# A change to a kernel

A Trainium2 kernel in raw Bass. Each change is traced through the code before it is run; then its result is given, and at the end why.

## The inputs

From the reference program:

~~~python
D_MODEL = 1024
BATCH = 1
SEQ = 512
DEPTH = 2
N_MIXERS = 2
N_SSD_LAYERS = (DEPTH + 1) // 2
N_HGRN_LAYERS = DEPTH // 2
SSD_EXPAND = 2
SSD_D_INNER = SSD_EXPAND * D_MODEL
SSD_HEAD_DIM = 64
SSD_N_HEADS = SSD_D_INNER // SSD_HEAD_DIM
SSD_N_GROUPS = 4
SSD_HEADS_PER_GROUP = SSD_N_HEADS // SSD_N_GROUPS
SSD_D_STATE = 128
SSD_CONV_WIDTH = 4
SSD_CHUNK = 128
SSD_BC_DIM = SSD_N_GROUPS * SSD_D_STATE
SSD_CONV_DIM = SSD_D_INNER + 2 * SSD_BC_DIM
SSD_IN_DIM = SSD_D_INNER + SSD_CONV_DIM + SSD_N_HEADS
HGRN_EXPAND = 128
HGRN_N_HEADS = D_MODEL // HGRN_EXPAND
HGRN_HEAD_V = D_MODEL // HGRN_N_HEADS
HGRN_CHUNK = 64
HGRN_IN_DIM = 4 * D_MODEL
D_FF = 4 * D_MODEL
PLE_DIM = 256
DEEPNORM_ALPHA = (2.0 * DEPTH) ** 0.25
DEEPNORM_BETA = (8.0 * DEPTH) ** -0.25
LN_EPS = 1e-5
RMS_EPS = 1e-5
DEPTH_2 = 1
CHUNK = 64
N_META = 16
Q_BLOCK = 128
N_PAD = Q_BLOCK - N_META
PREFIX = N_PAD + N_META
MIX_WIDTH = D_MODEL
RET_HEADS = 4
RET_DV = (MIX_WIDTH // 2) // RET_HEADS
def setup_inputs(seed=0):
    out = dict(first_inputs(seed))
    for name, value in second_inputs(seed + 1).items():
        if name != "x":
            out[name + "_2"] = value
    return out
def setup_inputs(seed=0):
    import zlib
    import numpy as np
    out = dict(_drawn_inputs(seed))
    spreads = {}
    factors = {'ssd_conv_b': 4.973,
     'ssd_d': 8.0,
     'ssd_norm_w': 7.175,
     'hgrn_norm_w': 8.0,
     'attn_norm_g_2': 3.463,
     'ret_norm_g_2': 7.634,
     'ffn_norm_g_2': 11.973,
     'conv_b_2': 33.252,
     'final_norm_g_2': 22.717}
    for name, (base, spread) in spreads.items():
        noise = np.random.default_rng([zlib.crc32(name.encode()), seed]).standard_normal(out[name].shape)
        drawn = base * np.exp(spread * noise) if base else spread * noise
        out[name] = __import__('jax').numpy.asarray(drawn.astype(out[name].dtype))
    for name, factor in factors.items():
        out[name] = (out[name] * factor).astype(out[name].dtype)
    return out
~~~

## The kernel

This version passes the check below. Parts that the changes do not touch are left out, as marked.

~~~python
from contextlib import ExitStack, contextmanager
import concourse.bass as bass
import numpy as np
from concourse import mybir
from concourse.alu_op_type import AluOpType as ALU
F32 = mybir.dt.float32
F32R = mybir.dt.float32r
U32 = mybir.dt.uint32
ACT = mybir.ActivationFunctionType
AX = mybir.AxisListType
P = 128
D = 1024
KD = D // P
T = 512
NCH = T // P
# ... lines 16 to 23 left out
DI = 2048
HEADS = 32
# ... lines 26 to 29 left out
F2T = FF2 // P
LEVELS = (64, 32, 16, 8, 4, 2, 1)
PROWS = (120, 109, 88)
N_PAR = 15
# ... lines 34 to 40 left out
LN_LO = 4
# ... lines 42 to 45 left out
CA_IDENT, CA_TRI, CA_ONES, CA_MASK = 0, P, 2 * P, 3 * P
# ... lines 47 to 72 left out
    plan, ends, at, chunk, left = {}, [], 0, 0, 0
# ... lines 74 to 93 left out
    def add(self, k=1):
        self.n += k
# ... lines 96 to 109 left out
        self.eng, self.sem, self.at = eng, sem, Count()
# ... lines 111 to 113 left out
    def wait(self, back=0):
# ... lines 115 to 123 left out
def consts_b():
# ... lines 125 to 139 left out
    half = 32
# ... lines 141 to 144 left out
def two_blocks(nc, x, p, ssd_w_in, ssd_conv_w, ssd_conv_b, ssd_dt_bias, ssd_a_log, ssd_d, ssd_norm_w,
               ssd_w_out, hgrn_w_in, hgrn_norm_w, hgrn_w_out, ln_g, ln_b, mlp_w1, mlp_w2,
               ple_w_proj, ple_w_gate, meta_tokens, attn_norm_g, w_in_2, forget_b, ret_norm_g,
               w_out_2, ffn_norm_g, w_up, conv_w_2, conv_b_2, w_down, final_norm_g,
               const_a, const_b, out):
    ctx = ExitStack()
    with ctx:
        def sb(name, shape, dt=F32, where=ctx):
            return where.enter_context(nc.sbuf_tensor(name, shape, dt))
        def sem(name):
            return ctx.enter_context(nc.semaphore(name))
        raw = sb("raw", [P, 2, 2048])
        w_hi = sb("w_hi", [P, 2, 2048], F32R)
        w_lo = sb("w_lo", [P, 2, 2048], F32R)
        res = sb("res", [P, KD, L2])
        ident_tri = sb("consts", [P, CA_MASK])
        pcol = sb("pcol", [P, 3, P])
        ident = ident_tri[:, CA_IDENT:CA_IDENT + P]
        tri = ident_tri[:, CA_TRI:CA_TRI + P]
        ones = ident_tri[:, CA_ONES:CA_ONES + P]
        b_hi = sb("b_hi", [P, KD, L2], F32R)
# ... lines 166 to 172 stand in the diff
        def col1(base, k):
            return pcol[:, 1, base + k:base + k + 1]
        C_NW, C_LG, C_LB, C_HN, C_AN, C_FN, C_FIN, C_RN = 0, 16, 48, 80, 81, 89, 97, 105
        dtp = small[:, 0:128].rearrange("p (c h) -> p c h", c=NCH)
        dap = small[:, 128:256].rearrange("p (c h) -> p c h", c=NCH)
        csp = sb("csp", [P, NCH, HEADS])
        dtep = sb("dtep", [P, NCH, HEADS])
        cdp = sb("cdp", [P, NCH, HEADS])
        bias32 = small[:, 256:288]
        nega = small[:, 288:320]
        dcol = small[:, 320:336]
        d32 = sb("d32", [P, HEADS])
        cst = sb("cst", [P, T], F32R)
        pick = sb("pick", [4 * HEADS, HEADS], F32R)
# ... lines 187 to 190 left out
        a_hi = sb("a_hi", [P, KD, L2], F32R, one)
        a_lo = sb("a_lo", [P, KD, L2], F32R, one)
        xc = sb("xc", [P, KD, L2], F32, one)
# ... lines 194 to 209 left out
        xtok = sb("xtok", [P, NCH, D], F32, start)
        wdt = sb("wdt", [P, KD, HEADS], F32, start)
        prow = sb("prow", [P, 3, P], F32, start)
# ... lines 213 to 274 left out
        mix.close()
        one.close()
        ps = ctx.enter_context(nc.psum_tensor("ps", [P, 8, 512], F32))
        bank = [ps[:, i, :] for i in range(8)]
        cs_bank = (bank[4], bank[5], bank[3])
# ... lines 280 to 285 stand in the diff
        free_act, free_dve = sem("free_act"), sem("free_dve")
        xc_ready, ahi_ready, alo_ready, res_ready = (sem("xc_ready"), sem("ahi_ready"),
                                                     sem("alo_ready"), sem("res_ready"))
        bhi_ready, blo_ready = sem("bhi_ready"), sem("blo_ready")
        act_own, dve_own = sem("act_own"), sem("dve_own")
        sum_ready, h_ready, alo_dve = sem("sum_ready"), sem("h_ready"), sem("alo_dve")
        mean_done, ln_xc, ln_sq, sq_used, rstd_ready = (sem("mean_done"), sem("ln_xc"), sem("ln_sq"),
                                                        sem("sq_used"), sem("rstd_ready"))
        pcol_done, pcol_ready = sem("pcol_done"), sem("pcol_ready")
        xt_done, dt_mm, da_ready, cs_mm, tot_mm, dt_tail = (sem("x_turned"), sem("dt_mm"), sem("da_ready"),
# ... lines 296 to 326 left out
        def hgrn_pool(pool, chunk, b_at, cut_lo):
# ... lines 328 to 331 left out
            def out_lo(h):
                pool.wait_ge(bhi_ready, b_at(1))
                nc.gpsimd.tensor_tensor(a_lo[:, h, 0:T], ho[:], a_hi[:, h, 0:T].bitcast(F32),
                                        ALU.subtract).then_inc(blo_ready, 1)
# ... lines 336 to 367 left out
        def hgrn_act(act, chunk, tile, fa, own, b_at, cut_hi):
# ... lines 369 to 373 left out
            for j in range(4):
# ... lines 375 to 378 left out
                for m in range(2):
                    act.wait_ge(tile_done, tile(1))
# ... lines 381 to 386 left out
            def forget(h):
                act.wait_ge(tile_done, t0 + (8 + 3 * h + 1))
# ... lines 389 to 396 left out
            def begin(h):
                level(h, 0)
                level(h, 1)
                act.wait_ge(tile_done, t0 + (8 + 3 * h + 2))
                nc.scalar.activation(hq[:], bank[0], ACT.Copy).then_inc(free_act, 1)
# ... lines 402 to 406 left out
            for h in range(8):
# ... lines 408 to 419 left out
                nc.scalar.activation(hkt[:, 0:3], bank[5][:, 0:3 * P].rearrange("p (c k) -> p c k", c=3),
                                     ACT.Copy).then_inc(kt_ready, 1)
                act.wait_ge(tile_done, t0 + (8 + 3 * h + 3))
                nc.scalar.activation(hvf[:], bank[2], ACT.Copy).then_inc(free_act, 1)
# ... lines 424 to 426 left out
                nc.scalar.activation(hvt[:], bank[4].rearrange("p (c v) -> p c v", c=NCH), ACT.Copy).then_inc(vt_ready, 1)
# ... lines 428 to 446 left out
                nc.scalar.activation(a_hi[:, h, 0:T], ho[:], ACT.Copy).then_inc(bhi_ready, 1)
# ... lines 448 to 454 left out
        def hgrn_dve(dve, tile, fd, own, b_at, add_to_res):
            assert fd() == FD_HGRN
            dve.wait_ge(s_mask, 16)
            dve.wait_ge(alo_ready, ALO[3] + KD)
            nc.vector.memset(hsc[:], 0.0).then_inc(sc_clear, 1)
            def forget(n):
                f = bank[1]
                dve.wait_ge(l_ready, n + 1)
                nc.vector.scalar_tensor_tensor(out=hlf[:], in0=f, scalar=0.0, in1=hlk[:], op0=ALU.min,
                                               op1=ALU.subtract).then_inc(lf_ready, 1)
# ... lines 465 to 472 left out
            def level(h, i, before=None):
# ... lines 474 to 480 left out
                nc.vector.tensor_tensor(halves_of(hdd[:, i % 4], m, True), up, ref,
                                        ALU.subtract).then_inc(dd_ready, 1)
                if before:
                    dve.wait_ge(*before)
                nc.vector.tensor_tensor(halves_of(hdd[:, i % 4], m, False), ref, low,
                                        ALU.subtract).then_inc(dd_ready, 1)
# ... lines 487 to 529 left out
        def hgrn_pe(pe, chunk, tile, fa, fd, last4, b_at, chunk_mm):
# ... lines 531 to 533 left out
            def tile_slice(n, k, b, hi, lo):
                slot, at = n % 2, UNIT * (n // 2 % 2)
                wh = w_hi[:, slot, at + k * P:at + (k + 1) * P]
                wl = w_lo[:, slot, at + k * P:at + (k + 1) * P]
# ... lines 538 to 540 left out
                if k == KD - 1:
                    last.then_inc(tile_done, 1)
                    tile.add()
            def slices():
                for n in range(24):
                    h, kind = n // 3, "fqv"[n % 3]
                    pe.wait_ge(wlo_ready, wlo0 + n)
# ... lines 548 to 556 left out
                for t in range(3):
                    pe.wait_ge(wlo_ready, wlo0 + (24 + t))
# ... lines 559 to 583 left out
            for h in range(8):
                def score(i):
# ... lines 586 to 591 left out
                    for c in range(NCH):
                        lo, up = slice(c * P, c * P + 64), slice(c * P + 64, (c + 1) * P)
# ... lines 594 to 650 left out
        s_meta, s_ff, s_constb, s_out = sem("meta_in"), sem("ff_in"), sem("const_b_in"), [sem(f"out_written{i}") for i in range(4)]
# ... lines 652 to 1151 left out
        def block2_pe(pe, chunk, tile, fa, fd, pe_turns, b_at, chunk_mm, sq_at):
# ... lines 1153 to 1178 left out
            def dense(t, slot, kt, cols, m, b, hi, lo, k0=0):
                wh = w_hi[:, slot, 0:kt * cols].rearrange("p (k n) -> p k n", k=kt)
                wl = w_lo[:, slot, 0:kt * cols].rearrange("p (k n) -> p k n", k=kt)
# ... lines 1182 to 1196 left out
            def slices():
# ... lines 1198 to 1212 left out
                for t in range(24, 40):
                    if t % 4 == 0:
                        pe.wait_ge(wlo_ready, chunk(3))
# ... lines 1216 to 1248 left out
            def turn_v(u):
# ... lines 1250 to 1256 left out
                nc.tensor.transpose(bank[6][0:META, 256:256 + P], fv[u % 2][:, 0:META], ident).then_inc(f_vt, 1)
            def turn_p(n):
# ... lines 1259 to 1274 left out
                nc.tensor.transpose(bank[6][0:rows, 0:q], fp[0:q, n % 2, 0:rows], ident[0:q, 0:q]).then_inc(f_pt, 1)
# ... lines 1276 to 1456 left out
            for s in range(2):
                for c in range(NCH):
                    if s and c >= 2:
                        pe.wait_ge(ot_ready, c - 1)
                    for k in range(4):
                        if c == 0:
                            pe.wait_ge(xc_ready, 9 * KD + 4 * s + k + 1)
# ... lines 1464 to 1468 left out
        def _(sp):
            chunk = Count()
            def load(slot, dst0, src0, dst1, src1):
                sp.wait_ge(wlo_ready, chunk(1))
                sp.dma_start(dst0, src0).then_inc(raw_in[slot], 16)
                sp.dma_start(dst1, src1).then_inc(raw_in[slot], 16)
                chunk.add()
            def load_cols(slot, w, kt, n0, n, k0=0):
                v = raw[:, slot, 0:kt * n].rearrange("p (k n) -> p k n", k=kt)
                h = kt // 2
                load(slot, v[:, 0:h], w[:, bass.ds(k0, h), bass.ds(n0, n)],
                     v[:, h:kt], w[:, bass.ds(k0 + h, kt - h), bass.ds(n0, n)])
            def load_pair(slot, w, na, nb):
                v = raw[:, slot, :].rearrange("p (k n) -> p k n", k=KD)
# ... lines 1483 to 1485 left out
            def mlp_loads(layer):
                w1, w2 = kpn(mlp_w1[layer]), kpn(mlp_w2[layer])
                with turns(sp, BLOCKS, {chunk: 8}) as b:
                    for j in range(4):
                        load_cols(j % 2, w1, KD, b * 1024 + j * 256, 256)
                    for j in range(4):
                        load_cols(j % 2, w2, KD, j * 256, 256, k0=b * KD)
            def ple_loads(layer):
                load_cols(0, kpn(ple_w_proj[layer]), 2, 0, D)
                for j in range(3):
# ... lines 1496 to 1510 stand in the diff
                    load_cols(chunk.n % 2, wo, 4, j * 512, 512, k0=g * 4)
            ssd_in(0)
            for g in range(GROUPS):
                for j in range(2):
                    load_cols(chunk.n % 2, w, KD, g * 512 + j * 256, 256)
                if g in (1, 2):
                    ssd_out(0, (g - 1,))
                elif g == 3:
# ... lines 1519 to 1526 left out
            for j in range(4):
                load_cols(j % 2, w, KD, 3 * D + j * 256, 256)
            for n in range(24):
                load_cols(n % 2, w, KD, n // 3 * P + (1, 0, 2)[n % 3] * D, P)
            for n in range(24, 32):
                load_cols(n % 2, kpn(hgrn_w_out[0]), KD, (n - 24) * P, P)
            mlp_loads(1)
            ple_loads(1)
            block2_sync(sp, chunk, load_cols, load_pair, kpn)
        @block.gpsimd
        def _(pool):
            chunk = Count()
            pub = Count()
            b_at = Count()
            nc.gpsimd.memset(lneps[:, 0:1], LN_EPS)
            nc.gpsimd.memset(lneps[:, 1:2], EPS_2)
# ... lines 1543 to 1548 stand in the diff
                for i in range(4):
                    piece = slice(at + i * q, at + (i + 1) * q)
                    last = nc.gpsimd.tensor_tensor(w_lo[:, slot, piece], raw[:, slot, i * q:(i + 1) * q],
                                                   w_hi[:, slot, piece].bitcast(F32), ALU.subtract)
                last.then_inc(wlo_ready, 1)
                chunk.add()
            def publish_lo(k):
                pool.wait_ge(ahi_ready, pub(1))
                nc.gpsimd.tensor_tensor(b_lo[:, k, 0:T], xc[:, k, 0:T], b_hi[:, k, 0:T].bitcast(F32),
                                        ALU.subtract).then_inc(alo_ready, 1)
                pub.add()
            def ln_lo(i):
                for k in range(LN_LO):
                    h = res if i % 2 else sq
                    pool.wait_ge(h_ready, i * LN_LO + (k + 1))
                    nc.gpsimd.tensor_tensor(a_lo[:, k, 0:T], h[:, k, 0:T], a_hi[:, k, 0:T].bitcast(F32),
                                            ALU.subtract).then_inc(alo_ready, 1)
                pub.add(KD)
            def ple_lo(i):
                for k in range(2):
                    pool.wait_ge(p_hi, 2 * i + (k + 1))
                    nc.gpsimd.tensor_tensor(plo[:, k], pf[:, k, :], phi[:, k].bitcast(F32), ALU.subtract).then_inc(p_lo, 1)
            def mlp_lo():
                cuts = (2048,) * 8
                with turns(pool, BLOCKS, {chunk: 8, b_at: KD}):
                    for j, n in enumerate(cuts):
                        cut_lo(j % 2, n)
                    b_at.add(KD)
            def ple_cuts(after=None):
                for j, n in enumerate((2048, 2048, 1024, 1024, 2048)):
                    cut_lo(j % 2, n)
                    if after:
                        for m in ((0,), (1, 2), (3, 4), (5,), (6, 7))[j]:
                            after(m)
            def ssd_cuts(*place):
# ... lines 1584 to 1595 stand in the diff
            def gated(g, j):
                pool.wait_ge(yv_ready, g * 4 + (j + 1))
                nc.gpsimd.tensor_tensor(xs2[g % 2][:, j], xs2[g % 2][:, j], zt[:, j], ALU.mult).then_inc(y_ready, 1)
            def ssd_lo(g):
                for j in range(4):
                    b = 4 * (g % 2) + j
                    pool.wait_ge(bhi_ready, b_at(1))
                    nc.gpsimd.tensor_tensor(b_lo[:, b, 0:T], xs2[g % 2][:, j], b_hi[:, b, 0:T].bitcast(F32),
                                            ALU.subtract).then_inc(blo_ready, 1)
# ... lines 1605 to 1648 left out
            for i in (1, 2):
                ssd_cuts("end", i)
            cut_lo(1)
# ... lines 1652 to 1656 left out
            hgrn_pool(pool, chunk, b_at, cut_lo)
            cut_lo(1)
# ... lines 1659 to 1662 left out
            ple_cuts()
            block2_pool(pool, chunk, pub, b_at, cut_lo)
        @block.scalar
        def _(act):
            chunk, tile, fa = Count(), Count(BASE), Count(BASE)
# ... lines 1668 to 1673 stand in the diff
            for src in (ssd_norm_w[0].rearrange("(t q) -> t q", q=P),
                        ln_g.rearrange("a b (t q) -> (a b t) q", q=P),
                        ln_b.rearrange("a b (t q) -> (a b t) q", q=P),
                        hgrn_norm_w, attn_norm_g[0].rearrange("(t q) -> t q", q=P),
                        ffn_norm_g[0].rearrange("(t q) -> t q", q=P),
                        final_norm_g.rearrange("(t q) -> t q", q=P),
                        ret_norm_g[0].rearrange("(t q) -> t q", q=P)):
# ... lines 1681 to 1693 stand in the diff
                nc.scalar.activation(w_hi[:, slot, at:at + n], raw[:, slot, 0:n], ACT.Copy).then_inc(whi_ready, 1)
                chunk.add()
            def half(c):
                if c.iv is None:
                    return 32 * (c.n // 2 + 1)
                assert c.per % 2 == 0
                return c.iv * (16 * c.per) + 32 * (c.n // 2 + 1)
            def publish(k):
                act.wait_ge(xc_ready, pub(1))
                nc.scalar.activation(b_hi[:, k, 0:T], xc[:, k, 0:T], ACT.Copy).then_inc(ahi_ready, 1)
                nc.scalar.activation(res[:, k, 0:T], xc[:, k, 0:T], ACT.Copy, scale=ALPHA).then_inc(res_ready, 1)
                pub.add()
            def to_res(k):
                act.wait_ge(xc_ready, pub(1))
                nc.scalar.activation(res[:, k, META:], xc[:, k, 0:T], ACT.Copy).then_inc(res_ready, 1)
                pub.add()
            def publish_ln(i, scale):
                for k in range(KD):
                    act.wait_ge(xc_ready, pub(k + 1))
                    nc.scalar.activation(a_hi[:, k, 0:T], xc[:, k, 0:T], ACT.Identity,
                                         bias=col1(C_LB, i * KD + k)).then_inc(ahi_ready, 1)
# ... lines 1715 to 1724 left out
                if scale == 1.0:
                    act.wait_ge(res_ready, RES_AT[i])
                    act.wait_ge(h_ready, (i + 1) * LN_LO)
                pub.add(KD)
            def ln_act(i):
                if i % 2 == 0:
                    cut_hi(1)
                act.wait_ge(alo_ready, ALO[(1, 2, 4, 5)[i]])
# ... lines 1733 to 1744 left out
            def mlp_act():
                with turns(act, BLOCKS, {chunk: 8, tile: 16, fa: 8, own.at: 8, b_at: KD}) as b:
                    for j in range(4):
                        for m in range(2):
                            k = 2 * j + m
                            act.wait_ge(tile_done, tile(1))
# ... lines 1751 to 1758 left out
                        cut_hi(j % 2)
                    for j in range(4):
                        tile.add(2)
                        cut_hi(j % 2)
            def p_act(i):
                for k in range(2):
                    act.wait_ge(pt_done, 2 * i + (k + 1))
                    own.did(nc.scalar.activation(pf[:, k, :], bank[p_bank[k]], ACT.Copy))
                    own.wait()
                    nc.scalar.activation(phi[:, k], bank[p_bank[k]], ACT.Copy).then_inc(p_hi, 1)
            def ple_act(after):
                tile.add(8)
                for j, n in enumerate((0, 2048, 1024, 1024, 2048)):
                    if n:
                        cut_hi(j % 2, n)
                    for m in range(2 if j < 3 else 1):
                        act.wait_ge(tile_done, tile(1))
                        m = 2 * j + m if j < 4 else 7
                        nc.scalar.activation(xc[:, m, 0:T], bank[gate_bank[m % 3]], ACT.Sigmoid).then_inc(free_act, 1)
                        fa.add()
# ... lines 1779 to 1789 stand in the diff
            for s in range(2):
                nc.scalar.activation(dcol[64 * s:64 * s + 64, :], d32[64 * s:64 * s + 64, s::2],
# ... lines 1792 to 1799 stand in the diff
            for i in range(4):
                rows = slice(HEADS * i, HEADS * (i + 1))
                nc.scalar.activation(pick[rows, :], ident[rows, rows], ACT.Copy).then_inc(pick_ready, 1)
            for i in range(2):
                nc.scalar.activation(cst[2 * HEADS:, i * 256:(i + 1) * 256], ident_tri[2 * HEADS:, 0:256], ACT.Copy,
                                     scale=0.0).then_inc(pick_ready, 1)
            def ssd_cuts(*place):
                for c, t in SSD_PLAN[place][2]:
                    tile.n = t + 1
                    if c + 2 <= 28:
                        cut_hi(c % 2)
# ... lines 1811 to 1817 left out
            nc.scalar.activation(nega, nega, ACT.Exp).then_inc(da_ready, 1)
# ... lines 1819 to 1828 left out
            def silu_z(g, i):
                t = SSD_TILES.index(("z", g, i))
                act.wait_ge(tile_done, BASE + t + 1)
# ... lines 1832 to 1847 left out
            def y_hi(g):
                for j in range(4):
                    act.wait_ge(yn_ready, g * 4 + (j + 1))
                    nc.scalar.activation(b_hi[:, 4 * (g % 2) + j, 0:T], xs2[g % 2][:, j], ACT.Copy).then_inc(bhi_ready, 1)
# ... lines 1852 to 1859 left out
            for g in range(GROUPS):
# ... lines 1861 to 1876 left out
                nc.scalar.activation(btok[:, :, :], bank[4].rearrange("p (c n) -> p c n", c=NCH),
                                     ACT.Copy).then_inc(bt_ready, 1)
                if g == 0:
                    act.wait_ge(cst_done, 1)
                    nc.scalar.activation(cst[0:2 * HEADS, :], bank[6][0:2 * HEADS, :], ACT.Copy).then_inc(cst_ready, 1)
# ... lines 1882 to 1904 left out
            def load_p(i):
                act.wait_ge(tile_done, tile())
# ... lines 1907 to 1929 left out
        def _(dve):
            tile, fd = Count(BASE), Count(BASE)
            own = Own(dve, dve_own)
            pub, b_at, ln = Count(), Count(), Count()
# ... lines 1934 to 1944 left out
            def add_to_res(n):
                for m in range(n):
                    dve.wait_ge(tile_done, tile(1))
# ... lines 1948 to 1951 left out
            def ln_dve(i):
                dve.wait_ge(alo_ready, ALO[(1, 2, 4, 5)[i]])
# ... lines 1954 to 1959 left out
                if i % 2:
                    for m in range(3):
                        dve.wait_ge(tile_done, tile(m + 1))
# ... lines 1963 to 1965 left out
                for k in range(KD):
                    nc.vector.scalar_tensor_tensor(out=xc[:, k, 0:T], in0=xc[:, k, 0:T], scalar=col1(C_LG, i * KD + k),
                                                   in1=bank[6], op0=ALU.mult, op1=ALU.mult).then_inc(xc_ready, 1)
                for k in range(LN_LO, KD):
                    dve.wait_ge(ahi_ready, pub(k + 1))
                    dve.wait_ge(xc_ready, pub(k + 1))
                    nc.vector.scalar_tensor_tensor(out=a_lo[:, k, 0:T], in0=xc[:, k, 0:T], scalar=col1(C_LB, i * KD + k),
                                                   in1=a_hi[:, k, 0:T].bitcast(F32), op0=ALU.add,
                                                   op1=ALU.subtract).then_inc(alo_dve, 1)
                pub.add(KD)
                res_at.add(KD - LN_LO if i % 2 else KD)
            def mlp_dve():
                dve.wait_ge(res_ready, res_at())
                with turns(dve, BLOCKS, {tile: 16, fd: 8, own.at: 5, b_at: KD}) as b:
                    for k in range(KD):
                        dve.wait_ge(bhi_ready, b_at(1))
                        nc.vector.tensor_tensor(b_lo[:, k, 0:T], hv[:, k % 4], b_hi[:, k, 0:T].bitcast(F32),
                                                ALU.subtract).then_inc(blo_ready, 1)
# ... lines 1984 to 1986 left out
            def ple_dve(i, fa0):
                dve.wait_ge(res_ready, res_at())
                dve.wait_ge(h_ready, (2 * i + 2) * LN_LO)
                dve.wait_ge(tile_done, tile(8))
                dve.wait_ge(proj_kept, 3 * (i + 1))
                for m in range(KD + 1):
# ... lines 1993 to 1997 left out
                    if m >= 1:
                        dve.wait_ge(free_dve, fd(-1 if m < KD else 0))
                        nc.vector.tensor_tensor(xc[:, m - 1, 0:T], xc[:, m - 1, 0:T], res[:, m - 1, 0:T],
                                                ALU.add).then_inc(xc_ready, 1)
# ... lines 2002 to 2015 stand in the diff
            dve.wait_ge(pcol_ready, 5)
            def ssd_evict(*place, keep=None):
                for t in SSD_PLAN[place][1]:
                    kind, g, i = SSD_TILES[t]
# ... lines 2020 to 2022 left out
                    dve.wait_ge(tile_done, BASE + t + 1)
# ... lines 2024 to 2052 left out
            nc.vector.tensor_tensor(sp0[:].rearrange("p (c h) -> p c h", c=NCH),
                                    bank[4][:, 0:128].rearrange("p (c h) -> p c h", c=NCH),
                                    bias32.unsqueeze(1).broadcast_to([P, NCH, HEADS]), ALU.add).then_inc(dt_tail, 1)
# ... lines 2056 to 2067 left out
            nc.vector.tensor_tensor(dtep[:], bank[5][:, 0:128].rearrange("p (c h) -> p c h", c=NCH), csp[:],
                                    ALU.subtract).then_inc(dt_tail, 1)
# ... lines 2070 to 2094 left out
            for g in range(GROUPS):
# ... lines 2096 to 2106 left out
                nc.vector.tensor_tensor(cbm[:], bank[5].rearrange("p (c l) -> p c l", c=NCH),
                                        tri.unsqueeze(1).broadcast_to([P, NCH, P]), ALU.mult).then_inc(cbm_ready, 1)
                if g == 0:
                    dve.wait_ge(cst_ready, 1)
                    nc.vector.tensor_tensor(cst[HEADS:2 * HEADS, :], bank[6][HEADS:2 * HEADS, :],
                                            cst[HEADS:2 * HEADS, :].bitcast(F32), ALU.subtract).then_inc(cst_split, 1)
                for c in range(3):
# ... lines 2114 to 2117 left out
                    else:
                        dve.wait_ge(hs_ready, g * 3 + c)
                        nc.vector.tensor_tensor(
                            hst[:, c].rearrange("p (h q) -> p h q", h=HPG),
                            hst[:, c - 1].rearrange("p (h q) -> p h q", h=HPG),
                            cdp[:, c, heads[g]].unsqueeze(2).broadcast_to([P, HPG, 64]), ALU.mult).then_inc(hs_decayed, 1)
# ... lines 2124 to 2156 left out
        def _(pe):
# ... lines 2158 to 2160 left out
            pub, b_at, sq_at = Count(), Count(), Count()
            def chunk_mm(slot, kt, cols, rhs, owner, banks=(0, 4), ready=None, far=None, n0=0, n=T, halves=1,
                         geo=None, late=None, opened=None):
                pe.wait_ge(wlo_ready, chunk(3))
                hi, lo = rhs
                owners = owner if isinstance(owner, tuple) else (owner,)
                wh = w_hi[:, slot, 0:kt * cols].rearrange("p (k n) -> p k n", k=kt)
                wl = w_lo[:, slot, 0:kt * cols].rearrange("p (k n) -> p k n", k=kt)
                where = []
                for m in range(cols // P):
# ... lines 2171 to 2188 left out
                    for k in range(kt):
                        if late is not None and m == 0 and k >= LN_LO:
                            pe.wait_ge(late[0], late[1] + (k - LN_LO + 1))
# ... lines 2192 to 2199 left out
                    last.then_inc(tile_done, 1)
# ... lines 2201 to 2211 left out
            def high_first(where, wh, wl, hi, lo, hi_from, lo_from, dve_from):
                for k in range(KD):
                    pe.wait_ge(ahi_ready, hi_from + (k + 1))
# ... lines 2215 to 2220 left out
                for k in (4, 5, 6, 7, 0, 1, 2, 3):
                    if k < LN_LO:
                        pe.wait_ge(alo_ready, lo_from + (k + 1))
                    else:
                        pe.wait_ge(alo_dve, dve_from + (k - LN_LO + 1))
                    for m, (b, c0, nn, hs, _) in enumerate(where):
# ... lines 2227 to 2230 left out
                        if k == 3:
                            last.then_inc(tile_done, 1)
# ... lines 2233 to 2264 left out
            def ple_pe(i, n, alo_from):
                fd0, fa0 = fd(), fa()
                assert fa0 == FA_PLE[i] and tile.n % 4 == 0
                def tile_of(slot, kt, cols, m, b, hi, lo):
                    wh = w_hi[:, slot, 0:kt * cols].rearrange("p (k n) -> p k n", k=kt)
                    wl = w_lo[:, slot, 0:kt * cols].rearrange("p (k n) -> p k n", k=kt)
# ... lines 2271 to 2275 left out
                    last.then_inc(tile_done, 1)
                    tile.add()
                def proj(m):
                    if m == 0:
                        pe.wait_ge(wlo_ready, chunk(3))
# ... lines 2281 to 2295 left out
                pe.wait_ge(wlo_ready, chunk(3))
                wh = w_hi[:, 1, :].rearrange("p (k n) -> p k n", k=KD)
                wl = w_lo[:, 1, :].rearrange("p (k n) -> p k n", k=KD)
                high_first([(gate_bank[m], 0, T, 1, fa) for m in range(2)], wh, wl, a_hi, a_lo, (2, 5)[i] * KD, alo_from,
                           (KD - LN_LO) * (2 * i + 2))
                tile.add(2)
                chunk.add()
                for m in range(2, KD):
                    wide = m < 6
                    if m % 2 == 0 or not wide:
                        pe.wait_ge(wlo_ready, chunk(3))
                    if m >= 3:
                        pe.wait_ge(free_act, fa0 + (m - 2))
                    for _ in tile_of((m // 2 + 1) % 2 if wide else m % 2, KD, 256 if wide else P, m % 2 if wide else 0,
                                     gate_bank[m % 3], lambda k: a_hi[:, k, 0:T], lambda k: a_lo[:, k, 0:T]):
                        pass
                    if m % 2 or not wide:
                        chunk.add()
# ... lines 2314 to 2350 stand in the diff
                    per = cols // P
                    if t < 2:
                        if t == 0:
                            first_tiles()
# ... lines 2355 to 2362 left out
                    if first:
                        pe.wait_ge(wlo_ready, chunk(3))
# ... lines 2365 to 2372 left out
                    hi, lo, k0 = (b_hi, b_lo, 4 * (g % 2)) if kind == "o" else (a_hi, a_lo, 0)
                    slot, m = chunk.n % 2, i % per
                    wh = w_hi[:, slot, :].rearrange("p (k n) -> p k n", k=kt)
                    wl = w_lo[:, slot, :].rearrange("p (k n) -> p k n", k=kt)
                    for k in range(kt):
# ... lines 2378 to 2380 left out
                        if k == kt - 1:
                            last.then_inc(tile_done, 1)
# ... lines 2383 to 2550 left out
~~~

## The check

Each version is built for the chip and then run in the instruction-level simulator with its race detector on. The run must end, and the outputs must be finite and agree with the reference within bounds. A version can fail by a data race, a semaphore race, a deadlock, NaN or inf, wrong values, a read of memory that it has not written, or a refusal by the build. The simulator fills memory that was never written with NaN and refuses most reads of bytes that still belong to an earlier tile.

## Change 1, to the kernel above

~~~diff
--- before.py
+++ after.py
@@ -166,7 +166,7 @@
         b_lo = sb("b_lo", [P, KD, L2], F32R)
         wff = sb("wff", [P, KD, 8])
         fb = sb("fb", [8, 1])
-        lneps = sb("lneps", [P, 6])
+        lneps = sb("lneps", [P, 8])
         small = sb("small", [P, 512])
         def conv_col(w, t):
             return pcol[:, 0, w * 24 + t:w * 24 + t + 1]
@@ -280,6 +280,8 @@
         FD_CONV = [BASE + sum(1 for k, h, i in SSD_TILES[:SSD_TILES.index(("c", g, 0))] if k != "z") for g in range(GROUPS)]
         s_mask, s_par, s_wdt, s_ptok = sem("masks_in"), sem("params_in"), sem("wdt_in"), sem("p_in")
         s_ident, s_x = sem("ident_in"), [sem(f"x_in{c}") for c in range(NCH)]
+        s_w0, w0_hi, w0_lo = sem("first_half_in"), sem("first_half_hi"), sem("first_half_lo")
+        turn_bank = (4, 5, 6, 7, 2, 3, 4, 5)
         raw_in = [sem("raw_in0"), sem("raw_in1")]
         whi_ready, wlo_ready = sem("whi_ready"), sem("wlo_ready")
         tile_done = sem("tile_done")
@@ -1496,15 +1498,30 @@
                     load_cols((j + 1) % 2, kpn(ple_w_gate[layer]), KD, j * 256, 256)
                 for j in range(2):
                     load_cols(j, kpn(ple_w_gate[layer]), KD, 768 + j * P, P)
-            for c in range(NCH):
-                sp.dma_start(xtok[:, c, :], x[0, c * P:(c + 1) * P, :]).then_inc(s_x[c], 16)
             w = kpn(ssd_w_in[0])
             wo = kpn(ssd_w_out[0])
+            xk = x[0].rearrange("(c q) d -> q c d", q=P)
+            w0 = raw[:, 0, :].rearrange("p (k n) -> p k n", k=KD)
+            for h in range(2):
+                half = slice(4 * h, 4 * h + 4)
+                for j in range(2):
+                    sp.dma_start(xtok[:, 2 * j:2 * j + 2, h * 512:(h + 1) * 512],
+                                 xk[:, 2 * j:2 * j + 2, h * 512:(h + 1) * 512]).then_inc(s_x[2 * h + j], 16)
+                sp.dma_start(w0[:, half], w[:, half, DI:DI + 256]).then_inc(raw_in[0] if h else s_w0, 16)
+            chunk.add()
             def ssd_in(g):
                 for j in range(2):
-                    load_cols(chunk.n % 2, w, KD, DI + g * 512 + j * 256, 256)
+                    if g or j:
+                        load_cols(chunk.n % 2, w, KD, DI + g * 512 + j * 256, 256)
                 if g == 0:
+                    sp.dma_start(prow[0:3 * F2T, 2, :], conv_w_2[0].rearrange("w (t q) -> (w t) q", q=P)).then_inc(s_par, 16)
+                    sp.dma_start(prow[3 * F2T:4 * F2T, 2, :], conv_b_2[0].rearrange("(t q) -> t q", q=P)).then_inc(s_par, 16)
+                    sp.dma_start(bias32, ssd_dt_bias.broadcast_to([P, HEADS])).then_inc(s_par, 16)
+                    sp.dma_start(nega, ssd_a_log.broadcast_to([P, HEADS])).then_inc(s_par, 16)
+                    sp.dma_start(d32[:], ssd_d.broadcast_to([P, HEADS])).then_inc(s_par, 16)
                     sp.dma_start(wdt[:], w[:, :, 5120:5152]).then_inc(s_wdt, 16)
+                    sp.dma_start(wff[:], w_in_2[0].rearrange("(k q) n -> q k n", q=P)[:, :, 3072:3080]).then_inc(s_ff, 16)
+                    sp.dma_start(fb[:], forget_b.rearrange("a h -> h a")).then_inc(s_ff, 16)
                 load_pair(chunk.n % 2, w, 2 * DI + g * P, 2 * DI + 512 + g * P)
             def ssd_out(g, halves=(0, 1)):
                 for j in halves:
@@ -1543,6 +1560,7 @@
             for j, s in enumerate((tile_done, free_act, free_dve)):
                 nc.gpsimd.memset(lneps[:, 3 + j:4 + j], 0.0).then_inc(s, BASE)
             nc.gpsimd.memset(lneps[:, 2:3], 0.0).then_inc(wlo_ready, 2)
+            nc.gpsimd.memset(lneps[:, 6:7], 0.0).then_inc(raw_in[0], 16)
             def cut_lo(slot, n=2048, at=0):
                 pool.wait_ge(whi_ready, chunk(1))
                 q = n // 4
@@ -1584,12 +1602,18 @@
                 for c, _ in SSD_PLAN[place][2]:
                     if c + 2 <= 28:
                         cut_lo(c % 2)
-            for k in range(LN_LO):
-                pool.wait_ge(ahi_ready, pub(k + 1))
-                nc.gpsimd.tensor_tensor(a_lo[:, k, 0:T], xc[:, k, 0:T], a_hi[:, k, 0:T].bitcast(F32),
-                                        ALU.subtract).then_inc(alo_ready, 1)
+            def first_lo(i):
+                piece = slice(i * 512, (i + 1) * 512)
+                return nc.gpsimd.tensor_tensor(w_lo[:, 0, piece], raw[:, 0, piece], w_hi[:, 0, piece].bitcast(F32),
+                                               ALU.subtract)
+            pool.wait_ge(w0_hi, 1)
+            first_lo(0)
+            first_lo(1).then_inc(w0_lo, 1)
+            pool.wait_ge(whi_ready, chunk(1))
+            first_lo(2)
+            first_lo(3).then_inc(wlo_ready, 1)
+            chunk.add()
             pub.add(KD)
-            cut_lo(0)
             cut_lo(1)
             for i in range(4):
                 ssd_cuts("in", i)
@@ -1668,6 +1692,7 @@
             own = Own(act, act_own)
             pub, b_at, ln, sq_at = Count(), Count(), Count(), Count()
             act.dma_start(ident_tri[:], const_a[:, 0:CA_MASK]).then_inc(s_ident, 16)
+            act.preload_act_table_set("natural_log_exp_and_others")
             act.dma_start(prow[0:96, 0, :], ssd_conv_w[0].rearrange("w (t q) -> (w t) q", q=P)).then_inc(s_par, 16)
             act.dma_start(prow[96:120, 0, :], ssd_conv_b[0].rearrange("(t q) -> t q", q=P)).then_inc(s_par, 16)
             row = 0
@@ -1681,13 +1706,6 @@
                 n = src.shape[0]
                 act.dma_start(prow[row:row + n, 1, :], src).then_inc(s_par, 16)
                 row += n
-            act.dma_start(prow[0:3 * F2T, 2, :], conv_w_2[0].rearrange("w (t q) -> (w t) q", q=P)).then_inc(s_par, 16)
-            act.dma_start(prow[3 * F2T:4 * F2T, 2, :], conv_b_2[0].rearrange("(t q) -> t q", q=P)).then_inc(s_par, 16)
-            act.dma_start(bias32, ssd_dt_bias.broadcast_to([P, HEADS])).then_inc(s_par, 16)
-            act.dma_start(nega, ssd_a_log.broadcast_to([P, HEADS])).then_inc(s_par, 16)
-            act.dma_start(d32[:], ssd_d.broadcast_to([P, HEADS])).then_inc(s_par, 16)
-            act.dma_start(wff[:], w_in_2[0].rearrange("(k q) n -> q k n", q=P)[:, :, 3072:3080]).then_inc(s_ff, 16)
-            act.dma_start(fb[:], forget_b.rearrange("a h -> h a")).then_inc(s_ff, 16)
             def cut_hi(slot, n=2048, at=0, done=None):
                 act.wait_ge(raw_in[slot], half(chunk))
                 act.wait_ge(tile_done, tile() if done is None else done)
@@ -1779,11 +1797,17 @@
                         tile.add()
                         if m:
                             after(m - 1)
-            act.preload_act_table_set("natural_log_exp_and_others")
-            for k in range(KD):
-                act.wait_ge(xc_ready, pub(k + 1))
-                nc.scalar.activation(a_hi[:, k, 0:T], xc[:, k, 0:T], ACT.Copy).then_inc(ahi_ready, 1)
-            cut_hi(0)
+            def first_hi(k):
+                act.wait_ge(xt_done, k + 1)
+                nc.scalar.activation(a_hi[:, k, 0:T], bank[turn_bank[k]], ACT.Copy).then_inc(ahi_ready, 1)
+            for k in range(4):
+                first_hi(k)
+            act.wait_ge(raw_in[0], half(chunk))
+            nc.scalar.activation(w_hi[:, 0, 1024:2048], raw[:, 0, 1024:2048], ACT.Copy).then_inc(whi_ready, 1)
+            chunk.add()
+            for k in range(4, KD):
+                first_hi(k)
+            cut_hi(1)
             act.wait_ge(pcol_done, 1)
             for i, n in enumerate(PROWS):
                 nc.scalar.activation(pcol[:, i, 0:n], bank[7][:, i * P:i * P + n], ACT.Copy).then_inc(pcol_ready, 1)
@@ -1792,8 +1816,8 @@
                                      ACT.Copy).then_inc(pcol_ready, 1)
             act.wait_ge(pcol_ready, 5)
             own.did(nc.scalar.activation(d32[:], pcol[:, 1, C_LB:C_LB + HEADS], ACT.Copy, scale=ALPHA))
-            cut_hi(1)
             for k in range(KD):
+                act.wait_ge(xc_ready, k + 1)
                 nc.scalar.activation(res[:, k, 0:T], xc[:, k, 0:T], ACT.Copy, scale=ALPHA).then_inc(res_ready, 1)
             pub.add(KD)
             act.wait_ge(s_ident, 16)
@@ -2002,14 +2026,18 @@
                 pub.add(KD)
                 tile.add(16)
             res_at = Count()
-            for k in range(KD):
-                dve.wait_ge(xt_done, k + 1)
-                nc.vector.tensor_copy(xc[:, k, 0:T], bank[k]).then_inc(xc_ready, 1)
-            for k in range(LN_LO, KD):
-                dve.wait_ge(ahi_ready, k + 1)
-                nc.vector.scalar_tensor_tensor(out=a_lo[:, k, 0:T], in0=xc[:, k, 0:T], scalar=1.0,
-                                               in1=a_hi[:, k, 0:T].bitcast(F32), op0=ALU.mult,
-                                               op1=ALU.subtract).then_inc(alo_dve, 1)
+            dve.wait_ge(s_w0, 16)
+            nc.vector.tensor_copy(w_hi[:, 0, 0:1024], raw[:, 0, 0:1024]).then_inc(w0_hi, 1)
+            for h in range(2):
+                for k in range(4 * h, 4 * h + 4):
+                    dve.wait_ge(xt_done, k + 1)
+                    nc.vector.tensor_copy(xc[:, k, 0:T], bank[turn_bank[k]]).then_inc(xc_ready, 1)
+                for k in range(4 * h, 4 * h + 4):
+                    dve.wait_ge(ahi_ready, k + 1)
+                    dve.wait_ge(xc_ready, k + 1)
+                    nc.vector.scalar_tensor_tensor(out=a_lo[:, k, 0:T], in0=xc[:, k, 0:T], scalar=1.0,
+                                                   in1=a_hi[:, k, 0:T].bitcast(F32), op0=ALU.mult,
+                                                   op1=ALU.subtract).then_inc(alo_dve if h else alo_ready, 1)
             pub.add(KD)
             res_at.add(KD)
             dve.wait_ge(s_par, 16 * N_PAR)
@@ -2314,37 +2342,52 @@
                 fa.add(8)
                 fd.add(8)
                 last4[:] = [(fd, fd.n - 2), (fd, fd.n - 1), (fd, fd.n), (fd, fd.n - 4)]
+            def turn_x(h):
+                for c in range(NCH):
+                    if c % 2 == 0:
+                        pe.wait_ge(s_x[2 * h + c // 2], 16)
+                    for k in range(4 * h, 4 * h + 4):
+                        last = nc.tensor.transpose(bank[turn_bank[k]][:, c * P:(c + 1) * P],
+                                                   xtok[:, c, k * P:(k + 1) * P], ident)
+                        if c == NCH - 1:
+                            last.then_inc(xt_done, 1)
+            def turn_params():
+                pe.wait_ge(s_par, 16 * N_PAR)
+                for i, n in enumerate(PROWS):
+                    last = nc.tensor.transpose(bank[7][:, i * P:i * P + n], prow[0:n, i, :], ident[0:n, 0:n])
+                last.then_inc(pcol_done, 1)
             pe.wait_ge(s_ident, 16)
-            for c in range(NCH):
-                pe.wait_ge(s_x[c], 16)
-                for k in range(KD):
-                    last = nc.tensor.transpose(bank[k][:, c * P:(c + 1) * P], xtok[:, c, k * P:(k + 1) * P], ident)
-                    if c == NCH - 1:
-                        last.then_inc(xt_done, 1)
-            pe.wait_ge(s_par, 16 * N_PAR)
-            pe.wait_ge(xc_ready, KD)
-            for i, n in enumerate(PROWS):
-                last = nc.tensor.transpose(bank[7][:, i * P:i * P + n], prow[0:n, i, :], ident[0:n, 0:n])
-            last.then_inc(pcol_done, 1)
+            turn_x(0)
             def first_tiles():
-                hi = [(k, m, w_hi, a_hi) for k in range(KD) for m in range(2)]
-                lo = [(k, m, w_hi, a_lo) for k in range(KD) for m in range(2)]
-                wl = [(k, m, w_lo, a_hi) for m in range(2) for k in range(KD)]
+                def products(w, v, k, end=False):
+                    for m in range(2):
+                        last = nc.tensor.matmul(bank[m], w[:, 0, k * 256 + m * P:k * 256 + (m + 1) * P], v[:, k, 0:T],
+                                                start=(w is w_hi and v is a_hi and k == 0), stop=end)
+                        if end:
+                            last.then_inc(tile_done, 1)
+                pe.wait_ge(w0_hi, 1)
+                for k in range(4):
+                    pe.wait_ge(ahi_ready, k + 1)
+                    products(w_hi, a_hi, k)
+                pe.wait_ge(xc_ready, 2)
+                turn_x(1)
+                pe.wait_ge(w0_lo, 1)
+                for k in range(4):
+                    products(w_lo, a_hi, k)
                 pe.wait_ge(whi_ready, 1)
-                for n, (k, m, w, v) in enumerate(hi + lo + wl):
-                    if v is a_lo and m == 0:
-                        if k < LN_LO:
-                            pe.wait_ge(alo_ready, k + 1)
-                        else:
-                            pe.wait_ge(alo_dve, k - LN_LO + 1)
-                    elif w is w_hi and m == 0:
-                        pe.wait_ge(ahi_ready, k + 1)
-                    if n == 4 * KD:
-                        pe.wait_ge(wlo_ready, 3)
-                    last = nc.tensor.matmul(bank[m], w[:, 0, k * 256 + m * P:k * 256 + (m + 1) * P], v[:, k, 0:T],
-                                            start=(n < 2), stop=(w is w_lo and k == KD - 1))
-                    if w is w_lo and k == KD - 1:
-                        last.then_inc(tile_done, 1)
+                for k in range(4, KD):
+                    pe.wait_ge(ahi_ready, k + 1)
+                    products(w_hi, a_hi, k)
+                for k in range(4):
+                    pe.wait_ge(alo_ready, k + 1)
+                    products(w_hi, a_lo, k)
+                turn_params()
+                pe.wait_ge(wlo_ready, 3)
+                for k in range(4, KD):
+                    products(w_lo, a_hi, k)
+                for k in range(4, KD):
+                    pe.wait_ge(alo_dve, k - LN_LO + 1)
+                    products(w_hi, a_lo, k, end=(k == KD - 1))
             def ssd_slices():
                 for t, (kind, g, i) in enumerate(SSD_TILES):
                     kt, cols = (4, 512) if kind == "o" else (KD, 256)
~~~

### Trace

1. Hunks in order.
- `lneps` grows from 6 to 8 columns.
- New semaphores `s_w0`, `w0_hi`, `w0_lo`; tuple `turn_bank = (4,5,6,7,2,3,4,5)`.
- SP: x arrives as four DMAs by column half; chunk 0 as two halves on `s_w0` and `raw_in[0]`; seven parameter DMAs move here.
- Pool: a memset of `lneps[:, 6:7]` adds 16 to `raw_in[0]`; `first_lo` replaces the `a_lo` loop and `cut_lo(0)`.
- ACT: table preload moves up; `first_hi` reads PSUM instead of `xc`; `cut_hi(1)` moves before the `pcol` copies; the `res` loop gains an `xc_ready` wait.
- DVE: cuts half of `w_hi`, copies `xc`, makes all eight `a_lo`.
- PE: `turn_x`, `turn_params` and a reordered `first_tiles`.

2. `lneps` and counts. Column 6 lies inside 8, and the extra space is 8 bytes per partition, too small to sum. `raw_in[0]`: `half(chunk)` with `chunk.n = 0` is 32; the memset gives 16 and the h=1 DMA gives 16. Could other increments reach 32? The next slot-0 load is chunk 2, behind `sp.wait_ge(wlo_ready, chunk(1))`, value 3; the memset base is 2, so it needs `first_lo(3)`, which waits for `whi_ready` 1, after ACT's wait. So 32 needs exactly those two. Chunk 2 then waits 64, which is 32 + 32. The DMA page asks that a DMA semaphore be dedicated and 0 at first DMA use; here a Pool increment of 16 may come first. The page names no failure for it and the sum is right, so a small doubt stays.

3. `s_par`. ACT keeps 2 + 8 DMAs, SP issues 5: 15 = `N_PAR`, and the visible waits ask for 240, the full sum. `s_ff` still gets two; its wait is not printed. The SP DMAs stand before `load_pair` (chunk 2) but after chunk 1's load, which waits for `wlo_ready` 2, met by the memset. They cannot be blocked behind PE.

4. Data of x and chunk 0. `s_x[2*h+j]` covers chunks 2j and 2j+1, columns h*512 to h*512+512. `turn_x(h)` at c=0 waits `s_x[2h]`, at c=2 `s_x[2h+1]`, and reads k = 4h..4h+3: the same bytes. `w0[:, half]` is 4 x 256 = 1024 columns of `raw`. DVE writes `w_hi[:,0,0:1024]` after `s_w0`; ACT writes 1024:2048 after `raw_in[0]`. Column DI:DI+256 equals the old load with g=j=0, and `chunk.add()` keeps `ssd_in(0)` at slot 1 for j=1.

5. Pool. `first_lo(0)` and `(1)` cover 0:1024 after `w0_hi`; `(2)` and `(3)` cover 1024:2048 after `whi_ready` 1. Each reads on every partition only what DVE, ACT and DMA wrote, so the Q7 cross-core hazard does not enter. `cut_lo(1)` then waits `whi_ready` 2, given by `cut_hi(1)`, whose `raw_in[1]` wait is 32 with chunk.n=1.

6. PSUM banks, PE against readers. `turn_x(0)` fills banks 4..7, `turn_x(1)` fills 2, 3, 4, 5. Can it overwrite 4 and 5 early? Before it PE has waited `ahi_ready` 4 (ACT reads of banks 4..7 done) and `xc_ready` 2 (DVE reads of 4 and 5 done). Both readers are covered. `turn_params` writes bank 7: PE has `ahi_ready` 4 and `alo_ready` 4, and DVE's fourth `alo_ready` follows `dve.wait_ge(xc_ready, k + 1)` with k=3, the bank 7 copy. PROWS at offsets 0, 128, 256 fit 512 columns. After `first_tiles`, `alo_dve` 4 implies `xc_ready` 8, so banks 2..5 are read out.

7. ACT against DVE. `first_hi(k)` and the DVE `xc` copy both wait only `xt_done` k+1 and read the same `bank[turn_bank[k]]`. Nothing separates them. The Trainium skill's PSUM page says a ScalarE read with a VectorE read on one bank and quadrant collides on the chip. Is it a fault in this check? Neither access writes, so no bytes depend on the order; the check runs in a simulator with a race detector. Whether that detector counts two reads as a bank conflict is not shown. This is the main risk, and it remains open.

8. Accumulation in banks 0 and 1. `start` holds only for w_hi, a_hi, k=0, once per m, each in its own bank. The products: hi·hi k 0..3, lo·hi 0..3, hi·hi 4..7, hi·lo 0..3, lo·hi 4..7, hi·lo 4..7: 24 per bank, none missing. The transposes between them hit banks 2..5 and 7, other zero regions. `end` is true only at the final k=7 group, so `tile_done` gets two increments as before. Waits by operand: `w0_hi`, `w0_lo`, `whi_ready` 1, `wlo_ready` 3, `ahi_ready` k+1, `alo_ready` 1..4, `alo_dve` 1..4. Each operand has one.

9. Deadlock. DVE needs `s_w0`, then `xt_done` 1..4 from `turn_x(0)`. ACT makes `ahi` 1..4 and `whi` 1 from DMA alone. PE passes to `turn_x(1)`; `xt_done` 5..8 frees ACT's and DVE's second halves. PE needs `w0_lo` from Pool (after `w0_hi`), then `whi_ready`, `ahi` 8, `alo_ready` 4, `s_par`, `wlo` 3, `alo_dve` 4. DVE's h=0 pass ends without needing `xt_done` 5. ACT waits `pcol_done` after `cut_hi(1)`, which needs only SP and `tile_done` BASE. No cycle.

10. Does moving `cut_hi(1)` remove an order? Formerly chunk 1's `wlo_ready` 4 came after the `pcol` reads of bank 7; now it may precede them. Chunk 2's `cut_hi`, through `ssd_cuts`, still follows them, so only the chunk 1 tiles lose the implication. Their banks are in left-out lines; that they use bank 7 is not shown.

11. Counter totals and memory. `alo_ready` still gains 4 and `alo_dve` 4; later Pool increments come behind `h_ready`, after PE has passed its waits. The `res` copies wait `xc_ready` k+1, replacing the order lost with the old `a_hi` loop. `xtok` and `prow` are now read inside `first_tiles`, but PE finishes those transposes before `tile_done` moves, which the shown eviction lines wait on. DVE and ACT operands (PSUM or SBUF in, SBUF out) are legal; Pool touches only SBUF.

12. Weighing. No fault is certain. The riskiest access is the rewrite of banks 4 and 5 by `turn_x(1)`, closed by `pe.wait_ge(xc_ready, 2)` with `ahi_ready` 4 before it. Left open are the paired PSUM reads of step 7, then the mixed semaphore of step 2 and the unseen banks of step 10. A pass is expected; should it fail, a bank conflict on the paired reads would most likely be met first.

Verdict before the run: it passes the check (chance of passing: 68 in 100).

### Result

The version failed with a data race.

~~~text
PsumBankConflict: PSUM bank conflict (core 0): Activation READ(ps) and the earlier DVE READ(ps) both use PSUM bank 4, partitions 0-31, and nothing orders them: the earlier instruction is DVE instruction #2 and engine Activation is only synchronized with DVE instructions through #0.
Prior Instruction I-4524 : DVE TensorCopy wait:S[x_turned]>=1 out=[dt.float32@xc_set:[[4224, 128], [1, 512]]] in=[dt.float32@ps_set+2048:[[4096, 128], [1, 512]]]  update:S[xc_ready]++1
[cut]
~~~

## Trying a fix

Step 7 found it: Activation's `first_hi` read and DVE's `xc` copy share bank 4, `turn_bank[0]`, both behind `xt_done` 1, the message's `x_turned`. Activation must wait for `xc_ready` k+1, which orders all eight pairs; the reverse order would need another wait in DVE's copy loop.

~~~diff
--- before.py
+++ after.py
@@ -1799,5 +1799,5 @@
                             after(m - 1)
             def first_hi(k):
-                act.wait_ge(xt_done, k + 1)
+                act.wait_ge(xc_ready, k + 1)
                 nc.scalar.activation(a_hi[:, k, 0:T], bank[turn_bank[k]], ACT.Copy).then_inc(ahi_ready, 1)
             for k in range(4):
~~~

Each `xc_ready` increment follows DVE's read of that bank, and DVE itself waited for the transpose, so Activation is ordered behind both. No count changes. DVE makes four copies before it waits for `ahi_ready`, so no cycle forms. PE still waits for both readers before it rewrites banks 4 and 5. The earlier `cut_hi(1)`, the mixed increments of `raw_in[0]` and left-out bank uses could still hide a second fault. Chance of passing: 85 in 100.

The patched version passed the check.

The run confirms that ordering Activation's bank reads behind DVE's copies removes the reported conflict and that nothing else in the change fails this check; the patched version was not run on a chip. The patch cures the fault and leaves `first_hi` reading PSUM directly. It gives up the overlap of the two engines' reads of each turned bank. The early `cut_hi(1)` and the 16 that Pool adds to `raw_in[0]` were not tested alone.

## Why change 1 failed

The PSUM page gives the rule that decides: two engines may not access one bank and quadrant at the same time, reads against reads included. Before the change, ACT waited for `xc_ready` and took `xc[:, k, 0:T]` as its source, so DVE alone read the turned banks. On a chip, overlapping reads would do harm: the page measured such a pair raising `PSUM_COLLISION` and returning mostly wrong data.

The trace in hindsight. Step 7 found the exact pair and cited the page that calls it a collision, then left it open because "Neither access writes". That set a byte-order idea of a race above the page's own rule; the result shows that the check reports such a bank conflict as a data race. No unseen line was needed to see that the pair was unordered, since both waits and both reads stand in the same diff.

Step 12 ranked this first among failures yet forecast a pass. Its "No fault is certain" was false by the page's rule, since no wait joins the two reads. The access it called the riskiest, the rewrite of banks 4 and 5, was the one that its own waits had closed.

Step 9 says that ACT makes `ahi` 1..4 and `whi` 1 "from DMA alone". That is false: `first_hi` waits for `xt_done` from PE's `turn_x(0)`, and ACT reaches the `whi_ready` increment only after four such calls. There is still no cycle at that point, because `turn_x(0)` itself waits only for DMAs.

Step 2 left a doubt about Pool's increment of 16 on `raw_in[0]`. The patched version keeps that increment and passes the check, which settles nothing for a chip. The order left open in step 10 is likewise unchanged in the patched version.

To carry over. When a change makes an engine read a PSUM bank directly instead of an SBUF copy, look for a wait between it and every other engine that touches that bank and quadrant, reads included, because a shared wait on the producer does not order two readers.
